# A change to a kernel

A Trainium2 kernel in raw Bass. Each change is traced through the code before it is run; then its result is given, and at the end why.

## The inputs

From the reference program:

~~~python
D_MODEL = 1024
BATCH = 1
SEQ = 256
DEPTH = 2
CTX_LEN = 256
GRID_W = 64
HEAD_DIM = 64
FOURIER_GROUPS = 6
FOURIER_WIDTH = FOURIER_GROUPS * HEAD_DIM
SWA_Q_HEADS = 8
SWA_KV_HEADS = 2
SWA_WIDTH = SWA_Q_HEADS * HEAD_DIM
WINDOW = 128
BLOCK = 128
CONV_WIDTH = 384
CONV_K = 3
DIFF_HEADS = 4
DIFF_V_DIM = 2 * HEAD_DIM
DIFF_WIDTH = DIFF_HEADS * DIFF_V_DIM
N_BRANCHES = 4
ROPE_BASE = 10000.0
NORM_EPS = 1e-6
NEG_INF = -1e30
IN_NAMES = ("a_x", "b_q", "b_k", "b_v", "c_x", "c_b", "c_c", "d_q", "d_k", "d_v",
            "z_a", "z_b", "z_c", "z_d", "m_g")
IN_SPLITS = (
    FOURIER_WIDTH,
    SWA_WIDTH, SWA_KV_HEADS * HEAD_DIM, SWA_KV_HEADS * HEAD_DIM,
    CONV_WIDTH, CONV_WIDTH, CONV_WIDTH,
    DIFF_HEADS * 2 * HEAD_DIM, DIFF_HEADS * 2 * HEAD_DIM, DIFF_WIDTH,
    FOURIER_WIDTH, SWA_WIDTH, CONV_WIDTH, DIFF_WIDTH,
    N_BRANCHES * D_MODEL,
)
IN_WIDTH = sum(IN_SPLITS)
kernel_name = "hybrid_fourier_swa_conv_diffattn_dit"
def setup_inputs(seed: int = 0) -> dict:
    key = jax.random.key(seed)
    ks = jax.random.split(key, 24)
    d = D_MODEL
    def nrm(k, shape, s):
        return jax.random.normal(k, shape, jnp.float32) * s
    return {
        "x": nrm(ks[0], (BATCH, SEQ, d), 1.0),
        "c": nrm(ks[1], (BATCH, d), 1.0),
        "ctx": nrm(ks[2], (BATCH, CTX_LEN, d), 1.0),
        "c_ctx": nrm(ks[3], (d,), 1.0),
        "norm_g": 1.0 + nrm(ks[4], (DEPTH, d), 0.02),
        "w_mod": nrm(ks[5], (DEPTH, d, 3 * d), 0.5 * d ** -0.5),
        "b_mod": nrm(ks[6], (DEPTH, 3 * d), 0.02),
        "w_in": nrm(ks[7], (DEPTH, d, IN_WIDTH), d ** -0.5),
        "q_norm_b": 1.0 + nrm(ks[8], (DEPTH, HEAD_DIM), 0.02),
        "k_norm_b": 1.0 + nrm(ks[9], (DEPTH, HEAD_DIM), 0.02),
        "sink_b": nrm(ks[10], (DEPTH, SWA_Q_HEADS), 0.5),
        "conv_w": nrm(ks[11], (DEPTH, CONV_K, CONV_WIDTH), CONV_K ** -0.5),
        "q_norm_d": 1.0 + nrm(ks[12], (DEPTH, HEAD_DIM), 0.02),
        "k_norm_d": 1.0 + nrm(ks[13], (DEPTH, HEAD_DIM), 0.02),
        "lam_q1": nrm(ks[14], (DEPTH, HEAD_DIM), 0.1),
        "lam_k1": nrm(ks[15], (DEPTH, HEAD_DIM), 0.1),
        "lam_q2": nrm(ks[16], (DEPTH, HEAD_DIM), 0.1),
        "lam_k2": nrm(ks[17], (DEPTH, HEAD_DIM), 0.1),
        "subln_d": 1.0 + nrm(ks[18], (DEPTH, DIFF_V_DIM), 0.02),
        "w_o_a": nrm(ks[19], (DEPTH, FOURIER_WIDTH, d), FOURIER_WIDTH ** -0.5),
        "w_o_b": nrm(ks[20], (DEPTH, SWA_WIDTH, d), SWA_WIDTH ** -0.5),
        "w_o_c": nrm(ks[21], (DEPTH, CONV_WIDTH, d), CONV_WIDTH ** -0.5),
        "w_o_d": nrm(ks[22], (DEPTH, DIFF_WIDTH, d), DIFF_WIDTH ** -0.5),
        "w_out": nrm(ks[23], (DEPTH, d, d), d ** -0.5),
    }
def setup_inputs(seed=0):
    import zlib
    import numpy as np
    out = dict(_drawn_inputs(seed))
    spreads = {}
    factors = {'norm_g': 6.379,
     'q_norm_b': 64.0,
     'k_norm_b': 64.0,
     'sink_b': 8.0,
     'q_norm_d': 64.0,
     'k_norm_d': 58.53,
     'lam_q1': 13.995,
     'lam_k1': 31.162,
     'lam_q2': 4.548,
     'lam_k2': 6.142,
     'subln_d': 64.0}
    for name, (base, spread) in spreads.items():
        noise = np.random.default_rng([zlib.crc32(name.encode()), seed]).standard_normal(out[name].shape)
        drawn = base * np.exp(spread * noise) if base else spread * noise
        out[name] = __import__('jax').numpy.asarray(drawn.astype(out[name].dtype))
    for name, factor in factors.items():
        out[name] = (out[name] * factor).astype(out[name].dtype)
    return out
~~~

## The kernel

This version passes the check below. Parts that the changes do not touch are left out, as marked.

~~~python
import math
from contextlib import ExitStack
import numpy as np
import concourse.bass as bass
from concourse import mybir
F32 = mybir.dt.float32
F32R = mybir.dt.float32r
ALU = mybir.AluOpType
ACT = mybir.ActivationFunctionType
AX = mybir.AxisListType
P = 128
D = 1024
KD = D // P
# ... lines 14 to 19 left out
FW, SW, KV, CW, DW = 384, 512, 128, 384, 512
# ... lines 21 to 24 left out
BIG = 2.0 ** 64
# ... lines 26 to 28 left out
COL = dict(zip(_NAMES, np.cumsum((0,) + _WIDTHS[:-1]).tolist()))
RAW = 4
HL = 4
# ... lines 32 to 36 left out
class Step:
    def __init__(self, kind, layer, *, branch=None, stream=None, part=None, g=None, kb=None, after=None,
                 turned=None, j=None, n=None, used=None, kt=None, gate=None, n_g=None, name=None, w=None,
# ... lines 40 to 46 stand in the diff
        self.name, self.w, self.toks, self.qk, self.root = name, w, toks, qk, root
        self.t, self.q, self.k, self.j0, self.x_uses = t, q, k, j0, x_uses
# ... lines 49 to 79 stand in the diff
        for stream in range(2 if layer == 0 else 1):
            for part in range(4):
# ... lines 82 to 84 left out
        turns = 4 if branch == "b" else 2
        periods = []
# ... lines 87 to 96 left out
def make_plan():
    p = Plan()
    turn_use = {}
    def w_in(layer, col):
        return ("w_in", layer, col, KD)
# ... lines 102 to 110 stand in the diff
                    if kind == "score":
# ... lines 112 to 117 stand in the diff
            kt = 3 if branch in "ac" else 4
# ... lines 119 to 179 stand in the diff
            for i in range(3):
                p.add("fourier_seq", layer, stream=s, i=i, after=after)
        after = p.uses
        for i in range(3):
            p.add("fourier_dim", layer, i=i, after=after)
        for i in range(3):
# ... lines 186 to 194 stand in the diff
            x_uses.append(s.uses[0])
    after = p.uses
# ... lines 197 to 203 stand in the diff
    steps = plan.steps
    with ExitStack() as ctx:
        def sb(name, shape, dt=F32):
            return ctx.enter_context(nc.sbuf_tensor(name, shape, dt))
        def sem(name):
            return ctx.enter_context(nc.semaphore(name))
        xT = sb("xT", [P, KD, TOK])
# ... lines 211 to 213 left out
        w_raw = sb("w_raw", [P, RAW, KD, P])
        w_hi = sb("w_hi", [P, HL, KD, P], F32R)
        w_lo = sb("w_lo", [P, HL, KD, P], F32R)
        qkv = sb("qkv", [P, 3, 4, TOK])
        y = sb("y", [P, 4, TOK])
        o_d = sb("o_d", [P, 4, TOK])
        g_hi = sb("g_hi", [P, 4, TOK], F32R)
        g_lo = sb("g_lo", [P, 4, TOK], F32R)
        prob = sb("prob", [P, 4, TOK])
        probT = sb("probT", [P, 2, 4, 256])
        gate_t = sb("gate_t", [P, 2, TOK])
        tA = sb("tA", [P, TOK])
        tB = sb("tB", [P, TOK])
        tC = sb("tC", [P, TOK])
        ident = sb("ident", [P, P])
        ones = sb("ones", [P, P])
# ... lines 230 to 233 left out
        vec = sb("vec", [P, V_ROWS])
        gains = sb("gains", [P, DEPTH, 4, HD])
# ... lines 236 to 241 stand in the diff
        ms = sb("ms", [P, 2, 4])
        rms = sb("rms", [P, 2, 4])
        minus_half = sb("minus_half", [P, 4])
        sm = sb("sm", [P, 32])
        sub_g = sb("sub_g", [P, DEPTH])
# ... lines 247 to 249 left out
        x_in = qkv[:, 0:2].rearrange("p a b t -> p (a b t)").rearrange("p (t d) -> p t d", d=D)
        sq_x = qkv[:, 0:2].rearrange("p a b t -> p (a b) t")
# ... lines 252 to 261 stand in the diff
        f_seq = qkv[:, 1:3].rearrange("p a b t -> p (a b) t")
        score_ps = ctx.enter_context(nc.psum_tensor("score_ps", [P, 4, TOK], F32))
        work_ps = ctx.enter_context(nc.psum_tensor("work_ps", [P, BANKS, TOK], F32))
# ... lines 265 to 271 stand in the diff
        const_landed = sem("const_landed")
        dft_landed = sem("dft_landed")
# ... lines 274 to 277 left out
        sil_ready = sem("sil_ready")
# ... lines 279 to 281 left out
        squares = sem("squares")
        half_set = sem("half_set")
        ms_ready = sem("ms_ready")
# ... lines 285 to 291 left out
        sq_ready = sem("sq_ready")
# ... lines 293 to 297 left out
        o_clamped = sem("o_clamped")
        o_normed = sem("o_normed")
# ... lines 300 to 306 left out
        dve_own = sem("dve_own")
        def full(eng, use):
            eng.wait_ge(bank_full[use % BANKS], use // BANKS + 1)
        def moved(eng, use):
            eng.wait_ge(bank_free[use % BANKS], use // BANKS + 1)
        def all_moved(eng, upto):
            for use in range(max(0, upto - BANKS), upto):
                moved(eng, use)
        def bank(use):
            return work_ps[:, use % BANKS]
# ... lines 317 to 320 left out
        def source(src):
            name, layer, col, kt = src
            w = a["w_in" if name == "heads" else name][layer].rearrange("(k p) n -> p k n", p=P)
            if name == "heads":
# ... lines 325 to 336 stand in the diff
        def _(sp):
# ... lines 338 to 352 stand in the diff
                for ap, c0, w in source(src):
                    sp.dma_start(w_raw[:, n % RAW, 0:src[3], c0:c0 + w], ap).then_inc(raw_landed[n % RAW], 16)
            for i in range(4):
                sp.wait_ge(row_out, i + 1)
                t, half = i // 2, i % 2
                sp.dma_start(out[0, t * P:(t + 1) * P, half * 512:(half + 1) * 512], prob[:, i]).then_inc(stored, 16)
            sp.wait_ge(stored, 64)
        @block.gpsimd
        def _(pool):
# ... lines 362 to 370 stand in the diff
                    nc.gpsimd.tensor_tensor(rms[:, r % 2, 0:n], ms[:, r % 2, 0:n], minus_half[:, 0:n],
                                            ALU.pow).then_inc(rms_ready, 1)
        @block.tensor
        def _(pe):
            def claim(use):
                if use >= BANKS:
                    moved(pe, use - BANKS)
            def done(ins, use):
                ins.then_inc(bank_full[use % BANKS], 1)
            def project(use, out_ap, tiles, hi, lo, cols, kt, weights_move=False, h_wait=None):
                claim(use)
                for k in range(kt):
                    if h_wait is not None:
# ... lines 384 to 395 left out
            for s in steps:
                L, u = s.layer, s.uses
                W = SEQ * streams(L)
                if s.tiles and s.kind != "conv":
                    pe.wait_ge(lo_ready, s.tiles[-1] + 1)
# ... lines 401 to 409 left out
                elif s.kind == "turn_x":
# ... lines 411 to 413 left out
                    for t in range(4):
                        last = nc.tensor.transpose(bank(u[0])[:, t * P:(t + 1) * P],
# ... lines 416 to 438 stand in the diff
                    for t in range(4):
                        last = nc.tensor.matmul(bank(u[1])[:, t * P:(t + 1) * P], ones[:], diag[:, t],
                                                start=True, stop=True)
# ... lines 442 to 448 stand in the diff
                                KD, True, wait)
                elif s.kind == "turn_qk":
# ... lines 451 to 456 left out
                elif s.kind in ("silu", "conv", "gate"):
                    for m, use in zip(s.tiles, u):
                        if s.kind == "conv":
                            pe.wait_ge(lo_ready, m + 1)
# ... lines 461 to 464 left out
                elif s.kind == "out":
                    project(u[0], bank(u[0])[:, 0:W], s.tiles, h_hi, h_lo, slice(0, W), KD,
                            h_wait=2 * KD * L + KD if s.j == 0 else None)
# ... lines 468 to 491 left out
                elif s.kind == "weigh":
# ... lines 493 to 503 left out
                    else:
                        for t in range(2):
                            for kb in range(s.kb):
                                last = nc.tensor.matmul(
                                    bank(u[0])[:, t * P:(t + 1) * P], probT[:, 0, kb, t * P:(t + 1) * P],
# ... lines 509 to 522 stand in the diff
                    claim(u[0])
# ... lines 524 to 544 left out
        def _(act):
            counts, last = {}, []
            def tick(ins, signal):
                counts[id(signal)] = counts.get(id(signal), 0) + 1
                ins.then_inc(signal, 1)
                last[:] = [signal, counts[id(signal)]]
            def free(ins, use):
                ins.then_inc(bank_free[use % BANKS], 1)
                last[:] = [bank_free[use % BANKS], use // BANKS + 1]
            def settle():
                if last:
# ... lines 556 to 569 stand in the diff
                act.dma_start(ap[:], c[name]).then_inc(const_landed, 16)
# ... lines 571 to 577 left out
            for i, name in enumerate(("q_norm_b", "k_norm_b", "q_norm_d", "k_norm_d")):
                for L in range(DEPTH):
                    c0 = (L * 4 + i) * HD
# ... lines 581 to 583 left out
            for ap, src in loads:
                act.dma_start(ap, src).then_inc(rows_landed, 16)
            def z_gate(s, use):
# ... lines 587 to 591 left out
                tick(nc.scalar.activation(g_hi[:, s.i, 0:W], tC[:, 0:W], ACT.Copy), g_hi_ready)
            for s in steps:
# ... lines 594 to 610 stand in the diff
                            moved(act, s.x_uses[k])
                        tick(nc.scalar.activation(sq_x[:, k], xT[:, k], ACT.Square), squares)
                    act.wait_ge(mod_ready, L + 1)
                    for k in range(KD):
                        act.wait_ge(scaled, KD * L + k + 1)
                        for st in range(2):
                            tick(nc.scalar.activation(mixed[:, k, wide(st)], mixed[:, k, wide(st)], ACT.Identity,
                                                 scale=amp[:, k, st:st + 1],
                                                 bias=modv[:, k, st:st + 1]), modulated)
# ... lines 620 to 626 stand in the diff
                                                      bank(use)[:, 0:256], ACT.Copy), use)
# ... lines 628 to 631 left out
                        act.wait_ge(ms_ready, s.root + i)
# ... lines 633 to 676 left out
                elif s.kind == "weigh":
                    full(act, u[0])
                    if s.branch == "b":
                        free(nc.scalar.activation(y[:, s.part, wide(s.stream)], bank(u[0])[:, 0:256], ACT.Copy), u[0])
                    else:
# ... lines 682 to 702 stand in the diff
                elif s.kind == "fourier_dim":
                    full(act, u[0])
                    free(nc.scalar.activation(y[:, s.i, 0:W], bank(u[0])[:, 0:W], ACT.Copy), u[0])
                elif s.kind == "merge" and s.branch == "a" and s.j == KD - 1:
                    full(act, u[0])
# ... lines 708 to 713 stand in the diff
        @block.vector
        def _(dve):
            counts, last = {}, []
            def tick(ins, signal):
                counts[id(signal)] = counts.get(id(signal), 0) + 1
                ins.then_inc(signal, 1)
                last[:] = [signal, counts[id(signal)]]
            def free(ins, use):
                ins.then_inc(bank_free[use % BANKS], 1)
                last[:] = [bank_free[use % BANKS], use // BANKS + 1]
            def settle():
                if last:
                    dve.wait_ge(*last)
            def link(ins):
                tick(ins, dve_own)
# ... lines 729 to 740 stand in the diff
                dve.wait_ge(h_hi_ready, count)
                tick(nc.vector.tensor_tensor(h_lo[:, k, 0:W], mixed[:, k, 0:W], h_hi[:, k, 0:W].bitcast(F32),
                                        ALU.subtract), h_lo_ready)
            def z_gate(s, use, y_ap):
                W = SEQ * streams(s.layer)
                dve.wait_ge(tanh_ready, s.z + 1)
                ins = nc.vector.scalar_tensor_tensor(tB[:, 0:W], th[:, 0:W], 1.0, bank(use)[:, 0:W], ALU.add, ALU.mult)
                free(ins, use)
                moved(dve, use)
                tick(nc.vector.tensor_tensor(tC[:, 0:W], tB[:, 0:W], y_ap, ALU.mult), gated)
# ... lines 751 to 756 stand in the diff
                    return
                s = waiting.pop()
# ... lines 759 to 766 left out
                else:
# ... lines 768 to 772 left out
                    for t in range(2):
                        ins = nc.vector.scalar_tensor_tensor(prob[:, t, 0:nk], prob[:, 2 + t, 0:nk],
# ... lines 775 to 777 left out
            for s in steps:
                L, u = s.layer, s.uses
# ... lines 780 to 788 stand in the diff
                    for i in range(2):
                        ins = nc.vector.tensor_tensor(tA[0:1, 128 * i:128 * i + 128].rearrange("p (l e) -> p l e", l=2),
# ... lines 791 to 811 left out
                    tick(nc.vector.scalar_tensor_tensor(sil[:].rearrange("p k s -> p s k"),
# ... lines 813 to 826 stand in the diff
                                                       g.unsqueeze(2).to_broadcast([P, KD, 2]),
                                                       ALU.add, ALU.mult), mod_ready)
                    else:
                        link(nc.vector.tensor_scalar(gatev[:], modv[:, 2 * KD:3 * KD, :], 0.25, None, ALU.mult))
                elif s.kind == "norm":
# ... lines 832 to 834 left out
                    for kd in range(4):
# ... lines 836 to 841 left out
                        for h in range(2):
                            ins = nc.vector.tensor_tensor(to[:, :, :, h], sn[:, :, :, h],
# ... lines 844 to 849 stand in the diff
                    tick(ins, ms_ready)
# ... lines 851 to 856 left out
                    for k in range(KD):
                        ins = nc.vector.tensor_tensor(mixed[:, k], xT[:, k], bank(u[1]), ALU.mult)
# ... lines 859 to 862 left out
                    free(nc.vector.tensor_copy(tB[:, 0:4], bank(u[1])[:, 0:4]), u[1])
                elif s.kind == "tokens" and s.name != "d_v":
# ... lines 865 to 872 stand in the diff
                        tick(nc.vector.tensor_scalar(ms[:, r % 2, 0:nh], tA[:, 0:nh], 1.0 / HD, EPS,
                                                ALU.mult, ALU.add), ms_ready)
# ... lines 875 to 923 left out
                elif s.kind == "merge":
# ... lines 925 to 930 left out
                    else:
# ... lines 932 to 934 left out
                        ins = nc.vector.tensor_tensor(mixed[:, s.j, 0:W], mixed[:, s.j, 0:W], tB[:, 0:W], ALU.add)
# ... lines 936 to 940 left out
                elif s.kind == "out":
                    full(dve, u[0])
                    for st in range(S):
                        ins = nc.vector.scalar_tensor_tensor(xT[:, s.j, wide(st)], bank(u[0])[:, wide(st)],
# ... lines 945 to 950 stand in the diff
                    if s.branch == "b" and s.stream == 0:
                        sv = score_ps[:].rearrange("p (e t) k -> p e t k", e=2)
                        for t, c0 in ((0, P), (1, 0)):
                            o = sv[:, :, t, c0:c0 + P]
                            ins = nc.vector.tensor_tensor(o, o, masks[:, t].unsqueeze(1).to_broadcast([P, 2, P]), ALU.add)
                        link(ins)
                    link(nc.vector.tensor_reduce(top, score_ps[:, :, 0:nk], AX.X, ALU.max))
                    if s.branch == "b":
                        c0 = 8 * L + 2 * s.part
# ... lines 960 to 967 left out
                    waiting.append(s)
                elif s.kind == "turn":
                    for i, use in enumerate(u):
                        if i % 2:
                            full(dve, use)
                            e, t = (i // 2, i % 2) if s.branch == "b" else (0, i)
# ... lines 974 to 989 stand in the diff
                                                     AX.X, ALU.add))
# ... lines 991 to 1004 left out
    norm = 1.0 / math.sqrt(SEQ * HD)
# ... lines 1006 to 1030 left out
    arrays, ins, consts = {}, {}, {}
# ... lines 1032 to 1034 left out
        ins[name] = nc.dram_tensor(f"in_{name}", v.shape, mybir.dt.from_np(v.dtype), kind="ExternalInput").ap()
# ... lines 1036 to 1042 left out
~~~

## The check

Each version is built for the chip and then run in the instruction-level simulator with its race detector on. The run must end, and the outputs must be finite and agree with the reference within bounds. A version can fail by a data race, a semaphore race, a deadlock, NaN or inf, wrong values, a read of memory that it has not written, or a refusal by the build. The simulator fills memory that was never written with NaN and refuses most reads of bytes that still belong to an earlier tile.

## Change 1, to the kernel above

~~~diff
--- before.py
+++ after.py
@@ -40,7 +40,7 @@
                  toks=None, qk=None, root=None, t=None, q=None, k=None, j0=None, x_uses=None, i=None,
                  z=None, before=None, weighed=None, half=None):
         self.kind, self.layer = kind, layer
-        self.tiles, self.mods, self.uses, self.first_tile, self.ahead = [], [], [], 0, 0
+        self.tiles, self.uses, self.first_tile = [], [], 0
         self.branch, self.stream, self.part, self.g, self.kb = branch, stream, part, g, kb
         self.after, self.turned, self.weighed, self.before = after, turned, weighed, before
         self.j, self.n, self.used, self.kt, self.gate, self.n_g = j, n, used, kt, gate, n_g
@@ -49,31 +49,19 @@
         self.i, self.z, self.half = i, z, half
 class Plan:
     def __init__(self):
-        self.steps, self.raw, self.split_raw, self.last_use = [], [], [], []
-        self.uses = self.groups = self.qk = self.roots = self.z = self.gates = self.mod_tiles = 0
-    def add(self, kind, layer, sources=(), mods=(), uses=1, **kw):
+        self.steps, self.tiles, self.last_use = [], [], []
+        self.uses = self.groups = self.qk = self.roots = self.z = self.gates = self.normed = 0
+    def add(self, kind, layer, sources=(), uses=1, **kw):
         s = Step(kind, layer, **kw)
         s.uses = list(range(self.uses, self.uses + uses))
         self.uses += uses
-        s.first_tile = len(self.split_raw)
-        for i, src in enumerate(mods):
-            s.mods.append(len(self.raw))
-            last = i == len(mods) - 1
-            self.raw.append((src, None, ("use", s.uses[0]) if last else ("tile", self.mod_tiles + 1)))
-            self.mod_tiles += not last
+        s.first_tile = len(self.tiles)
         for i, src in enumerate(sources):
-            s.tiles.append(len(self.split_raw))
-            self.split_raw.append(len(self.raw))
-            self.raw.append((src, s.tiles[-1], None))
+            s.tiles.append(len(self.tiles))
+            self.tiles.append(src)
             self.last_use.append(s.uses[i] if kind == "conv" else s.uses[-1])
         self.steps.append(s)
         return s
-    def look_ahead(self):
-        barrier = len(self.raw) + RAW
-        for s in reversed(self.steps):
-            s.ahead = min(s.first_tile + HL, sum(n < barrier for n in self.split_raw))
-            if s.mods:
-                barrier = s.mods[0] + RAW
     def attention(self, branch, layer):
         after = self.uses
         groups = []
@@ -102,9 +90,14 @@
     def merge_phase(layer, branch, index, periods):
         n_g = p.z
         merges = []
-        for j in range(KD):
-            for k in range(len(periods) * j // KD, len(periods) * (j + 1) // KD):
-                for kind, uses, group in periods[k]:
+        for j in range(KD + 1):
+            lo, hi = (len(periods) - 1) * j // KD, (len(periods) - 1) * (j + 1) // KD
+            if layer:
+                lo, hi = (j // 2, j // 2 + 1) if j % 2 == 0 else (0, 0)
+            elif j == KD:
+                hi = len(periods)
+            for period in periods[lo:hi] if periods else []:
+                for kind, uses, group in period:
                     s = p.add(kind, layer, uses=uses, **group)
                     if kind == "turn":
                         turn_use[s.g] = s.uses[-1]
@@ -112,6 +105,8 @@
                         s.turned = turn_use.get(s.g - 1)
                     if kind == "weigh":
                         s.after = turn_use[s.g] + 1
+            if j == KD:
+                break
             s = p.add("gate", layer, [w_in(layer, COL["m_g"] + index * D + j * P)], j=j,
                       n=p.gates, used=merges[-2] if j >= 2 else None)
             p.gates += 1
@@ -119,61 +114,77 @@
             m = p.add("merge", layer, [("w_o_" + branch, layer, j * P, kt)], j=j, kt=kt,
                       branch=branch, n=s.n, gate=s.uses[0], n_g=n_g)
             merges.append(m.uses[0])
-    def tokens(layer, name, w, src, toks, waiting):
-        s = p.add("tokens", layer, src, uses=len(toks), name=name, w=w, toks=toks, qk=p.qk,
-                  root=p.roots)
-        if name != "d_v":
-            p.qk += len(toks)
-            p.roots += len(toks)
-        for t in waiting:
-            p.add("turn_qk", layer, **t)
-        if name == "d_v":
-            return []
-        return [dict(name=name, w=w, t=t, q=s.qk + i) for i, t in enumerate(toks)]
+    waiting = []
+    def turn_waiting(layer, left, in_use=None):
+        while len(waiting) > left:
+            s = p.add("turn_qk", layer, **waiting.pop(0))
+            if in_use is not None:
+                s.first_tile = in_use
+    def tokens(layer, name, w, src, toks):
+        first = len(p.tiles)
+        for t in toks:
+            last = p.uses
+            s = p.add("tokens", layer, src if t == toks[0] else [], name=name, w=w, t=t, qk=p.qk, root=p.roots)
+            s.tiles, s.first_tile = [first, first + 1], first
+            if name != "d_v":
+                waiting.append(dict(name=name, w=w, t=t, q=p.qk))
+                p.qk += 1
+                p.roots += 1
+            turn_waiting(layer, 2, first if t != toks[-1] else None)
+        p.last_use[first] = p.last_use[first + 1] = last
+    def modulation(layer, j0, n):
+        for w in range(n // 2):
+            p.add("mod", layer, [("w_mod", layer, (j0 + 2 * w + i) * P, KD) for i in range(2)], w=w)
+        p.add("mod_turn", layer, j0=j0, n=n)
     p.add("rows", 0, uses=3)
     for k in range(KD):
         p.add("turn_x", 0, k=k)
-    p.add("mod", 0, mods=[("w_mod", 0, j * P, KD) for j in range(16)], j0=0, n=16)
+    modulation(0, 0, 16)
     x_uses = None
     for layer in range(DEPTH):
         both = layer == 0
         p.add("norm", layer, uses=2, root=p.roots, after=p.uses, x_uses=x_uses)
         p.roots += 1
-        waiting = []
         for name in ("d_q", "d_k", "d_v"):
             toks = list(range(4 if both or name != "d_q" else 2))
             for w in range(2):
                 c0 = COL[name] + 2 * P * w
-                waiting = tokens(layer, name, w, [w_in(layer, c0), w_in(layer, c0 + P)], toks, waiting)
+                tokens(layer, name, w, [w_in(layer, c0), w_in(layer, c0 + P)], toks)
+        turn_waiting(layer, 0)
         for i in range(3):
             p.add("conv", layer, [w_in(layer, COL[x] + i * P) for x in ("c_x", "c_c", "c_b", "z_c")],
                   uses=4, i=i, z=p.z, before=p.steps[-1].uses[1] if i else None)
             p.z += 1
         merge_phase(layer, "c", 2, p.attention("d", layer))
-        p.add("d_norm", layer, uses=4 if both else 2, root=p.roots)
-        p.roots += 4 if both else 2
-        waiting = []
+        def d_root(toks):
+            p.add("d_root", layer, uses=0, toks=toks, root=p.roots, n=p.normed, after=p.uses)
+            p.roots += len(toks)
+            p.normed += len(toks)
+            return [dict(t=t, n=p.normed - len(toks) + i) for i, t in enumerate(toks)]
+        turns = d_root([0, 1])
         for w in range(3):
             toks = list(range(4 if both or w == 2 else 2))
             if w < 2:
                 src = [("heads", layer, COL["b_q"] + (2 * w + i) * HD, KD) for i in range(2)]
             else:
                 src = [w_in(layer, COL["b_k"]), w_in(layer, COL["b_v"])]
-            waiting = tokens(layer, "b_q" if w < 2 else "b_k", w, src, toks, waiting)
+            tokens(layer, "b_q" if w < 2 else "b_k", w, src, toks)
+            for t in turns:
+                p.add("d_turn", layer, **t)
+            turns = d_root([2, 3]) if both and w == 0 else []
         for i in range(4):
             p.add("silu", layer, [w_in(layer, COL["z_d"] + i * P)], i=i, z=p.z)
             p.z += 1
-            if i == 1:
-                for t in waiting:
-                    p.add("turn_qk", layer, **t)
+            turn_waiting(layer, 0)
         merge_phase(layer, "d", 3, p.attention("b", layer))
         weighed = [s for s in p.steps if s.kind == "weigh"][-1].uses[0]
         for i in range(4):
+            if i == 2:
+                assert len(p.tiles) % HL == 0
+                p.add("fourier_in", layer, [w_in(layer, COL["a_x"] + n * P) for n in range(3)],
+                      uses=4 if both else 2, weighed=weighed)
             p.add("silu", layer, [w_in(layer, COL["z_b"] + i * P)], i=i, z=p.z)
             p.z += 1
-        for i in range(3):
-            p.add("fourier_in", layer, [w_in(layer, COL["a_x"] + i * P)],
-                  uses=4 if both else 2, i=i, weighed=weighed)
         after = p.uses
         merge_phase(layer, "b", 1, [])
         for s in range(2 if both else 1):
@@ -186,9 +197,9 @@
             p.add("silu", layer, [w_in(layer, COL["z_a"] + i * P)], i=i, z=p.z)
             p.z += 1
         merge_phase(layer, "a", 0, [])
-        p.add("mod", layer, mods=[("w_mod", layer, j * P, KD) for j in range(16, 24)], j0=16, n=8)
+        modulation(layer, 16, 8)
         if both:
-            p.add("mod", 1, mods=[("w_mod", 1, j * P, KD) for j in range(16)], j0=0, n=16)
+            modulation(1, 0, 16)
         x_uses = []
         for j in range(KD):
             s = p.add("out", layer, [("w_out", layer, j * P, KD)], j=j)
@@ -197,7 +208,6 @@
     for t in range(2):
         for half in range(2):
             p.add("turn_out", 1, t=t, half=half, after=after)
-    p.look_ahead()
     return p
 def hybrid_backbone(nc, a, c, out):
     plan = make_plan()
@@ -236,6 +246,7 @@
         tail = sb("tail", [P, 18])
         c_th = sb("c_th", [P, 16])
         sil = sb("sil", [P, KD, 2])
+        sil4 = sb("sil4", [P, KD, 4], F32R)
         modv = sb("modv", [P, 24, 2])
         amp = sb("amp", [P, KD, 2])
         gatev = sb("gatev", [P, KD, 2])
@@ -252,10 +263,11 @@
         vec_rows = prob[0:V_ROWS, 0, 0:P]
         row = prob[0:1, 1:3].rearrange("p a t -> p (a t)")
         lam_rows = probT[0:1, 0, 0:2].rearrange("p a t -> p (a t)").rearrange("p (i l e) -> p i l e", i=4, l=2)
+        mod_rows = prob[0:4].rearrange("p a t -> p (a t)")
         diag = tA[:].rearrange("p (t q) -> p t q", t=4)
         conv_x = probT[:, 0, 0:2].rearrange("p a t -> p (a t)")
         conv_u = prob[:, 0:2].rearrange("p a t -> p (a t)")[:, 0:2 * 258].rearrange("p (s t) -> p s t", s=2)
-        qn = o_d[:, 0:2].rearrange("p a t -> p (a t)").rearrange("p (r n) -> p r n", n=256)
+        qn = prob[:, 2:4].rearrange("p a t -> p (a t)").rearrange("p (r n) -> p r n", n=256)
         sq, th = gate_t[:, 0], gate_t[:, 1]
         dft_seq = probT[:, 0].rearrange("p k t -> p (k t)").rearrange("p (a n) -> p a n", a=2)
         u_a = qT
@@ -265,7 +277,7 @@
         raw_landed = [sem(f"raw_landed{i}") for i in range(RAW)]
         bank_full = [sem(f"bank_full{i}") for i in range(BANKS)]
         bank_free = [sem(f"bank_free{i}") for i in range(BANKS)]
-        mod_read = sem("mod_read")
+        sq_summed = sem("sq_summed")
         hi_ready = sem("hi_ready")
         lo_ready = sem("lo_ready")
         x_landed = sem("x_landed")
@@ -325,12 +337,12 @@
                 return [(w[:, :, col:col + HD], 0, HD), (w[:, :, col + 4 * HD:col + 5 * HD], HD, HD)]
             return [(w[:, :, col:col + P], 0, P)]
         landed_at, per_slot = [], [0] * RAW
-        for n, (src, _, _) in enumerate(plan.raw):
+        for n, src in enumerate(plan.tiles):
             per_slot[n % RAW] += 16 * len(source(src))
             landed_at.append(per_slot[n % RAW])
         def raw_wait(eng, n):
             eng.wait_ge(raw_landed[n % RAW], landed_at[n])
-        dft_before = {plan.split_raw[s.tiles[0]]: s.weighed for s in steps if s.kind == "fourier_in" and s.i == 0}
+        dft_before = {s.tiles[-1] + 1: s.weighed for s in steps if s.kind == "fourier_in"}
         turn_of = {s.q: s.uses[0] for s in steps if s.kind == "turn_qk"}
         block = ctx.enter_context(nc.Block())
         @block.sync
@@ -338,15 +350,9 @@
             for t in range(4):
                 src = a["x"][0] if t < 2 else a["ctx"][0]
                 sp.dma_start(x_in[:, t], src[(t % 2) * P:(t % 2 + 1) * P, :]).then_inc(x_landed, 16)
-            for n, (src, m, _) in enumerate(plan.raw):
+            for n, src in enumerate(plan.tiles):
                 if n >= RAW:
-                    _, m_old, read = plan.raw[n - RAW]
-                    if m_old is not None:
-                        sp.wait_ge(lo_ready, m_old + 1)
-                    elif read[0] == "use":
-                        full(sp, read[1])
-                    else:
-                        sp.wait_ge(mod_read, read[1])
+                    sp.wait_ge(lo_ready, n - RAW + 1)
                 if n in dft_before:
                     full(sp, dft_before[n])
                     sp.dma_start(dft_seq, c["dft_seq"]).then_inc(dft_landed, 16)
@@ -362,9 +368,9 @@
             nc.gpsimd.memset(minus_half[:], -0.5).then_inc(half_set, 1)
             pool.wait_ge(half_set, 1)
             for s in steps:
-                if s.kind not in ("norm", "tokens", "d_norm") or (s.kind == "tokens" and s.name == "d_v"):
+                if s.kind not in ("norm", "tokens", "d_root") or s.name == "d_v":
                     continue
-                for i in range(1 if s.kind == "norm" else len(s.uses)):
+                for i in range(len(s.toks) if s.kind == "d_root" else 1):
                     r = s.root + i
                     n = 2 if s.kind == "tokens" and s.name == "b_k" else 4
                     pool.wait_ge(ms_ready, r + 1)
@@ -416,23 +422,27 @@
                                                    x_in[:, t, s.k * P:(s.k + 1) * P], ident[:])
                     done(last, u[0])
                 elif s.kind == "mod":
-                    pe.wait_ge(sil_ready, 1)
+                    pe.wait_ge(sil_ready, 2)
                     claim(u[0])
-                    for i, n in enumerate(s.mods):
-                        raw_wait(pe, n)
-                        for k in range(KD):
-                            last = nc.tensor.matmul(bank(u[0])[:, 2 * i:2 * i + 2], w_raw[:, n % RAW, k, :],
-                                                    sil[:, k, :], start=(k == 0), stop=(k == KD - 1))
-                        if i < len(s.mods) - 1:
-                            last.then_inc(mod_read, 1)
+                    m = s.tiles[0] % HL
+                    for k in range(KD):
+                        for w in (w_hi, w_lo):
+                            last = nc.tensor.matmul(bank(u[0])[0:4, 0:256], sil4[:, k, :], w[:, m:m + 2, k, :],
+                                                    start=(k == 0 and w is w_hi), stop=(k == KD - 1 and w is w_lo))
+                    done(last, u[0])
+                elif s.kind == "mod_turn":
+                    all_moved(pe, u[0])
+                    claim(u[0])
+                    for i in range(s.n):
+                        last = nc.tensor.transpose(bank(u[0])[:, 4 * i:4 * i + 4], mod_rows[:, i * P:(i + 1) * P],
+                                                   ident[0:4, 0:4])
                     done(last, u[0])
                 elif s.kind == "norm":
-                    pe.wait_ge(squares, KD * (L + 1))
+                    pe.wait_ge(sq_summed, L + 1)
                     claim(u[0])
                     for t in range(4):
-                        for k in range(KD):
-                            last = nc.tensor.matmul(bank(u[0])[:, t:t + 1], sq_x[:, k, t * P:(t + 1) * P],
-                                                    ones[:, 0:1], start=(k == 0), stop=(k == KD - 1))
+                        last = nc.tensor.matmul(bank(u[0])[:, t:t + 1], sq_x[:, 0, t * P:(t + 1) * P],
+                                                ones[:, 0:1], start=True, stop=True)
                     done(last, u[0])
                     claim(u[1])
                     pe.wait_ge(diag_ready, L + 1)
@@ -442,7 +452,7 @@
                     done(last, u[1])
                 elif s.kind in ("tokens", "fourier_in"):
                     n = P * len(s.tiles)
-                    for t, use in enumerate(u):
+                    for t, use in enumerate(u, s.t or 0):
                         wait = 2 * KD * L if first_h[L] else None
                         first_h[L] = False
                         project(use, bank(use)[:, 0:n], s.tiles, h_hi, h_lo, slice(t * P, (t + 1) * P),
@@ -509,14 +519,13 @@
                                     v_tok[:, tb + kb, s.part * P:(s.part + 1) * P],
                                     start=(kb == 0), stop=(kb == s.kb - 1))
                     done(last, u[0])
-                elif s.kind == "d_norm":
-                    for t, use in enumerate(u):
-                        claim(use)
-                        pe.wait_ge(o_normed, (4 if L else 0) + t + 1)
-                        for i in range(4):
-                            last = nc.tensor.transpose(bank(use)[:, i * P:(i + 1) * P],
-                                                       o_d[:, t, i * P:(i + 1) * P], ident[:])
-                        done(last, use)
+                elif s.kind == "d_turn":
+                    claim(u[0])
+                    pe.wait_ge(o_normed, s.n + 1)
+                    for i in range(4):
+                        last = nc.tensor.transpose(bank(u[0])[:, i * P:(i + 1) * P],
+                                                   o_d[:, s.t, i * P:(i + 1) * P], ident[:])
+                    done(last, u[0])
                 elif s.kind == "fourier_seq":
                     all_moved(pe, s.after)
                     pe.wait_ge(dft_landed, 16 * (L + 1))
@@ -556,14 +565,13 @@
                     act.wait_ge(*last)
             split = [0]
             def split_hi(upto):
-                while split[0] < min(upto, len(plan.split_raw)):
+                while split[0] < min(upto, len(plan.tiles)):
                     m = split[0]
-                    n = plan.split_raw[m]
-                    kt = plan.raw[n][0][3]
-                    raw_wait(act, n)
+                    kt = plan.tiles[m][3]
+                    raw_wait(act, m)
                     if m >= HL:
                         full(act, plan.last_use[m - HL])
-                    tick(nc.scalar.activation(w_hi[:, m % HL, 0:kt], w_raw[:, n % RAW, 0:kt], ACT.Copy), hi_ready)
+                    tick(nc.scalar.activation(w_hi[:, m % HL, 0:kt], w_raw[:, m % RAW, 0:kt], ACT.Copy), hi_ready)
                     split[0] += 1
             for ap, name in ((ident, "ident"), (dft_dim, "dft_dim"),
                              (rope, "rope"), (masks, "masks")):
@@ -594,17 +602,21 @@
                 L, u = s.layer, s.uses
                 settle()
                 W = SEQ * streams(L)
-                split_hi(s.ahead)
+                split_hi(s.first_tile + HL)
                 if s.kind == "rows":
                     act.wait_ge(lam_sums, 1)
                     tick(nc.scalar.activation(lam_tmp[:, 4:8], lam_tmp[:, 0:4], ACT.Exp), lam_exp)
                     act.wait_ge(vec_ready, 1)
                     tick(nc.scalar.activation(c_th[:], vec[:, V_C:V_C + 16], ACT.Tanh, scale=0.5), c_tanh)
+                elif s.kind == "mod":
+                    full(act, u[0])
+                    free(nc.scalar.activation(mod_rows[:, 256 * s.w:256 * (s.w + 1)], bank(u[0])[0:4, 0:256],
+                                              ACT.Copy), u[0])
                 elif s.kind == "turn_x":
                     full(act, u[0])
                     free(nc.scalar.activation(xT[:, s.k], bank(u[0]), ACT.Copy), u[0])
                 elif s.kind == "norm":
-                    for k in range(KD):
+                    for k in range(0 if L == 0 else KD - 1, KD):
                         if L == 0:
                             all_moved(act, s.after)
                         else:
@@ -620,7 +632,7 @@
                         act.wait_ge(modulated, 2 * (KD * L + k + 1))
                         tick(nc.scalar.activation(h_hi[:, k], mixed[:, k], ACT.Copy), h_hi_ready)
                 elif s.kind == "tokens":
-                    for i, (use, t) in enumerate(zip(u, s.toks)):
+                    for i, (use, t) in enumerate(((u[0], s.t),)):
                         full(act, use)
                         if s.name == "d_v":
                             free(nc.scalar.activation(v_tok[:, t, s.w * 256:(s.w + 1) * 256],
@@ -682,21 +694,21 @@
                         free(nc.scalar.activation(
                             o_d[:, 2 * s.stream:2 * s.stream + 2, s.part * P:(s.part + 1) * P],
                             bank(u[0])[:, 0:256].rearrange("p (t e) -> p t e", t=2), ACT.Copy), u[0])
-                elif s.kind == "d_norm":
-                    all_moved(act, u[0])
-                    for t in range(len(u)):
-                        act.wait_ge(ms_ready, s.root + t)
-                        act.wait_ge(o_clamped, (4 if L else 0) + t + 1)
-                        tick(nc.scalar.activation(sq, (tB, tC)[t % 2][:], ACT.Square, scale=1.0 / BIG ** 0.5), sq_ready)
-                    for t, use in enumerate(u):
-                        full(act, use)
-                        free(nc.scalar.activation(y[:, :, t * P:(t + 1) * P],
-                                                  bank(use).rearrange("p (i q) -> p i q", i=4),
-                                                  ACT.Copy, scale=sub_g[:, L:L + 1]), use)
+                elif s.kind == "d_root":
+                    all_moved(act, s.after)
+                    for i, t in enumerate(s.toks):
+                        act.wait_ge(ms_ready, s.root + i)
+                        act.wait_ge(o_clamped, s.n + i + 1)
+                        tick(nc.scalar.activation(sq, (tB, tC)[i][:], ACT.Square, scale=1.0 / BIG ** 0.5), sq_ready)
+                elif s.kind == "d_turn":
+                    full(act, u[0])
+                    free(nc.scalar.activation(y[:, :, s.t * P:(s.t + 1) * P],
+                                              bank(u[0]).rearrange("p (i q) -> p i q", i=4),
+                                              ACT.Copy, scale=sub_g[:, L:L + 1]), u[0])
                 elif s.kind == "fourier_in":
                     for t, use in enumerate(u):
                         full(act, use)
-                        free(nc.scalar.activation(u_a[:, t, s.i * P:(s.i + 1) * P], bank(use)[:, 0:P], ACT.Copy), use)
+                        free(nc.scalar.activation(u_a[:, t, 0:FW], bank(use)[:, 0:FW], ACT.Copy), use)
                 elif s.kind == "fourier_seq":
                     full(act, u[0])
                     free(nc.scalar.activation(f_seq[:, 3 * s.stream + s.i], bank(u[0]), ACT.Copy), u[0])
@@ -708,6 +720,9 @@
                     for k in range(KD):
                         act.wait_ge(mixed_ready, KD * L + k + 1)
                         tick(nc.scalar.activation(h_hi[:, k, 0:W], mixed[:, k, 0:W], ACT.Copy), h_hi_ready)
+                elif s.kind == "out" and L == 0 and s.j:
+                    moved(act, u[0] - 1)
+                    tick(nc.scalar.activation(sq_x[:, s.j - 1], xT[:, s.j - 1], ACT.Square), squares)
                 elif s.kind == "turn_out":
                     full(act, u[0])
                     tick(nc.scalar.activation(prob[:, 2 * s.t + s.half], bank(u[0]), ACT.Copy), row_out)
@@ -729,12 +744,11 @@
                 settle()
             split = [0]
             def split_lo(upto):
-                while split[0] < min(upto, len(plan.split_raw)):
+                while split[0] < min(upto, len(plan.tiles)):
                     m = split[0]
-                    n = plan.split_raw[m]
-                    kt = plan.raw[n][0][3]
+                    kt = plan.tiles[m][3]
                     dve.wait_ge(hi_ready, m + 1)
-                    tick(nc.vector.tensor_tensor(w_lo[:, m % HL, 0:kt], w_raw[:, n % RAW, 0:kt],
+                    tick(nc.vector.tensor_tensor(w_lo[:, m % HL, 0:kt], w_raw[:, m % RAW, 0:kt],
                                             w_hi[:, m % HL, 0:kt].bitcast(F32), ALU.subtract), lo_ready)
                     split[0] += 1
             def h_lo_part(k, count, W):
@@ -751,6 +765,11 @@
                 dve.wait_ge(g_hi_ready, s.z + 1)
                 tick(nc.vector.tensor_tensor(g_lo[:, s.i, 0:W], tC[:, 0:W], g_hi[:, s.i, 0:W].bitcast(F32),
                                         ALU.subtract), g_lo_ready)
+            def add_square(layer, k):
+                dve.wait_ge(squares, KD * layer + k + 1)
+                tick(nc.vector.tensor_tensor(sq_x[:, 0], sq_x[:, 0], sq_x[:, k], ALU.add),
+                     sq_summed if k == KD - 1 else dve_own)
+                settle()
             waiting = []
             def normalise():
                 if not waiting:
@@ -780,9 +799,9 @@
                 settle()
                 S = streams(L)
                 W = SEQ * S
-                split_lo(s.ahead)
-                if s.kind in ("turn", "merge", "d_norm", "silu"):
+                if s.kind != "weigh":
                     normalise()
+                split_lo(s.first_tile + HL)
                 if s.kind == "rows":
                     dve.wait_ge(rows_landed, 16 * 19)
                     lam_v = lam_rows.rearrange("p (a b) l e -> p a b l e", b=2)
@@ -813,14 +832,20 @@
                                                    c_th[:].rearrange("p (s k) -> p s k", s=2), 1.0,
                                                    vec[:, V_C:V_C + 16].rearrange("p (s k) -> p s k", s=2),
                                                    ALU.add, ALU.mult), sil_ready)
-                elif s.kind == "mod":
+                    settle()
+                    link(nc.vector.tensor_copy(sil4[:, :, 0:2], sil[:]))
+                    tick(nc.vector.tensor_tensor(sil4[:, :, 2:4], sil[:], sil4[:, :, 0:2].bitcast(F32),
+                                                 ALU.subtract), sil_ready)
+                elif s.kind == "mod_turn":
                     full(dve, u[0])
                     bias = vec[:, V_BMOD + 24 * L + s.j0:V_BMOD + 24 * L + s.j0 + s.n]
-                    ins = nc.vector.scalar_tensor_tensor(
-                        modv[:, s.j0:s.j0 + s.n, :], bank(u[0])[:, 0:2 * s.n].rearrange("p (j s) -> p j s", s=2), 0.5,
-                        bias.unsqueeze(2).to_broadcast([P, s.n, 2]), ALU.mult, ALU.add)
-                    free(ins, u[0])
+                    sums_v = tA[:, 0:2 * s.n].rearrange("p (j s) -> p j s", s=2)
+                    free(nc.vector.tensor_reduce(sums_v, bank(u[0])[:, 0:4 * s.n].rearrange("p (j a s) -> p j s a", a=2, s=2),
+                                                 AX.X, ALU.add), u[0])
                     moved(dve, u[0])
+                    link(nc.vector.scalar_tensor_tensor(modv[:, s.j0:s.j0 + s.n, :], sums_v, 0.5,
+                                                        bias.unsqueeze(2).to_broadcast([P, s.n, 2]),
+                                                        ALU.mult, ALU.add))
                     if s.j0 == 0:
                         g = vec[:, V_NORM + KD * L:V_NORM + KD * (L + 1)]
                         tick(nc.vector.scalar_tensor_tensor(amp[:], modv[:, KD:2 * KD, :], 1.0,
@@ -844,6 +869,8 @@
                                                           gv[:, :, 1 - h].unsqueeze(1).to_broadcast([P, 2, 2, 16]),
                                                           ALU.mult)
                     link(ins)
+                    for k in range(1 if L == 0 else KD - 1, KD):
+                        add_square(L, k)
                     full(dve, u[0])
                     r = s.root
                     ins = nc.vector.tensor_scalar(ms[:, r % 2], bank(u[0])[:, 0:4], 1.0 / D, EPS, ALU.mult, ALU.add)
@@ -865,8 +892,7 @@
                     nh = 2 if s.name == "b_k" else 4
                     n = nh * HD
                     kd = KINDS.index(s.name)
-                    for i, (use, t) in enumerate(zip(u, s.toks)):
-                        q, r = s.qk + i, s.root + i
+                    for use, t, q, r in ((u[0], s.t, s.qk, s.root),):
                         dve.wait_ge(sq_ready, r - L)
                         link(nc.vector.tensor_reduce(tA[:, 0:nh], sq[:, 0:n].rearrange("p (h e) -> p h e", e=HD),
                                                      AX.X, ALU.add))
@@ -945,6 +971,9 @@
                                                              gatev[:, s.j, st:st + 1], xT[:, s.j, wide(st)],
                                                              ALU.mult, ALU.add)
                     free(ins, u[0])
+                    if L == 0 and s.j >= 2:
+                        settle()
+                        add_square(1, s.j - 1)
                 elif s.kind == "score":
                     nk = s.kb * P
                     dve.wait_ge(scores_done, s.g + 1)
@@ -974,16 +1003,16 @@
                             free(nc.vector.tensor_copy(
                                 probT[:, e, 0:s.kb, t * P:(t + 1) * P],
                                 bank(use)[:, 0:s.kb * P].rearrange("p (k q) -> p k q", k=s.kb)), use)
-                elif s.kind == "d_norm":
+                elif s.kind == "d_root":
                     def clamp(t):
                         tick(nc.vector.tensor_scalar((tB, tC)[t % 2][:], o_d[:, t], BIG, -BIG, ALU.min, ALU.max),
                              o_clamped)
-                    all_moved(dve, u[0])
-                    clamp(0)
-                    for t in range(len(u)):
-                        r = s.root + t
+                    all_moved(dve, s.after)
+                    clamp(s.toks[0])
+                    for i, t in enumerate(s.toks):
+                        r = s.root + i
                         dve.wait_ge(sq_ready, r - L)
-                        if t + 1 < len(u):
+                        if i + 1 < len(s.toks):
                             clamp(t + 1)
                             settle()
                         link(nc.vector.tensor_reduce(tA[:, 0:4], sq.rearrange("p (h e) -> p h e", e=P),
~~~

### Trace

1. Hunks in order.
- Step/Plan: `mods`, `ahead`, `raw`, `split_raw` and `look_ahead` go; one `tiles` list remains.
- `merge_phase`: runs to `KD + 1`, with the last period after the last merge.
- `tokens`: one step per token tile, with turns lagging by two.
- `modulation`: `mod` windows plus `mod_turn`; `d_norm` becomes `d_root`/`d_turn`; `fourier_in` handles three tiles at once, earlier.
- Buffers: new `sil4` and `mod_rows` (prob partitions 0-3); `qn` moves from `o_d` to `prob[:, 2:4]`; `sq_summed` replaces `mod_read`.
- SP: one ring wait; dft load keyed on the tile after the fourier tiles.
- PE, ACT, DVE, pool: the matching bodies; squares are now summed on DVE, layer 1's partly inside `out`.

2. Tile counts. `w[:, m:m + 2, k, :]` needs m of at most 2, so an even m (0 or 2) fits. The first modulation takes tiles 0-15. Layer 0 then adds 12 token tiles (28), 12 conv (40), merge 16 (56), b tokens 6 (62), silu 4 (66), merge 16 (82), silu 2 (84). 84 % 4 = 0, so the assert holds and the fourier tiles 84, 85, 86 take slots 0-2. Then silu 2 (89), merge 16 (105), z_a 3 (108), merge 16 (124): `modulation(0,16,8)` starts at slot 0. It ends at 132, the next modulation at 148, out at 156. Layer 1 reaches 156 + 66 + 2 = 224, again a multiple of 4. Every `mod` pair and token pair starts on an even slot.

3. Ring and prefetch. SP waits `lo_ready >= n - RAW + 1` before refilling a slot; `w_lo` of tile n-4 is computed after `hi_ready`, so both readers have finished. Can `split_hi(s.first_tile + HL)` wait on the future? At first tile f it needs `last_use` up to f-1. A token step keeps `first_tile = first`, so it needs only earlier groups. A turn inside a group gets `in_use = first`; after the group's last token it gets first+2 and needs `last_use[first] = last`, the token just issued on PE. `d_root` and `d_turn` come after complete groups. No cycle.

4. Does the dft load block SP wrongly? `dft_before` has key 87. SP stops there for `full(sp, weighed)`, the last b weigh. That weigh step has first_tile 82 and asks for tiles through 85; tile 87 is first asked for by `fourier_in` (84 + 4 = 88), after the weigh. PE has finished reading `probT[:, 0]` when the bank is full.

5. `mod`. PE waits `sil_ready` 2: DVE ticks once for `sil`, settles, links the copy of the high part, and ticks after the residual. Columns 0:4 of `sil4` are therefore written. The output is `bank[0:4, 0:256]`, 1 KiB, inside one bank; start only at k=0 with `w_hi`, stop at k=7 with `w_lo`. Both operands are F32R, written through F32R outputs. ACT copies window w to `256*w`; w=7 ends at 2048 = 4*512, the row's length.

6. Is `mod_rows` complete when `mod_turn` transposes it? `all_moved(pe, u[0])` covers the last BANKS uses; earlier windows were waited on through `claim`. Outputs are `[128, 4]` at columns 4i, 64 at most. Column order is (hi s0, hi s1, lo s0, lo s1), and `(j a s) -> p j s a` adds the a pair. `tA` gets 32 floats; its last PE reader, `diag`, precedes the full bank. `moved` orders the reduce before the next DVE op, and the link orders `modv` before `amp`.

7. What else lives in prob then? At the start, `vec_rows` and `row` are used in `rows`; `sil_ready` comes at the end of the shown DVE body there, and the `mod` bank is full only after PE's earlier reads. At the second modulation, PE has passed every attention turn. Between modulation(0,16) and modulation(1,0), ACT rewrites prob only after a `mod` matmul that follows the transposes on PE, whose matmuls complete in program order, as the Trainium skill states (TensorE page).

8. `qn` in `prob[:, 2:4]`: 1024 floats, four slots of 256. Conv uses `prob[:, 0:2]`, disjoint. Before b tokens, DVE passes `all_moved` and evacuates odd turns, so PE's reads of old probabilities are done. All `turn_qk` steps are flushed before either attention. The slot-reuse wait stands in left-out lines; with a lag of two, the turn of q-4 is issued before token q, so such a wait can be met.

9. Square sums. Layer 0: ACT makes eight squares, DVE adds k=1..7, and k=7 ticks `sq_summed` to 1. Layer 1: at out j=1 ACT waits `moved(u[0]-1)`, the use of out j=0, and squares `xT[:, 0]`; j=7 squares k=6. DVE at j=2 adds k=1 on `squares >= 10`: eight from layer 0 plus k=0,1, and ACT's j=2 makes k=1. j=7 adds k=6. The norm makes and adds k=7, and `sq_summed` reaches 2. DVE frees its out bank before waiting, so there is no circle. `sq_x` overlays `u_a` and `f_seq`; ACT itself evacuated `fourier_dim`, so PE's reads have ended.

10. `d_root`/`d_turn`. Counts: layer 0 n=0 and 2, layer 1 n=4. ACT reads `(tB, tC)[i]`; DVE writes `(tB, tC)[t % 2]` for t=0,1 and 2,3: the same buffers. `sq_ready >= r - L` counts one square per non-norm root in step order on both engines. Pool iterates `s.toks` in that order too. PE's `o_normed >= n + 1` is met by the DVE `d_root` before the turn. The second root's `all_moved` covers only uses of earlier steps. `sq` overlays `gate_t[:, 0]`: ACT waits for `o_clamped`, ticked on DVE after the merges. `o_d` no longer overlaps `qn`, which closes the interleaving with b tokens.

11. Periods. `attention` is mostly left out. Layer 0 takes all periods whatever the length. Layer 1 takes five, indices 0-4; with one stream and four parts, four groups plus a drain fit. This rests on unseen lines. `normalise` at every step but `weigh` handles the pending score before any new one, and its ACT input comes from the score step.

12. `fourier_in`: 384 columns fit a bank and land in `u_a[:, t, 0:FW]`; PE's last reads of qT precede the full bank. `all_moved(pe, s.after)` plus claims cover the evacuations. Space grows by 128 bytes; semaphores stay equal in number.

13. No fault stands. The riskiest access is layer 1's squares written into `sq_x` during layer 0's `out`, closed by `moved(act, u[0] - 1)` and ACT's own evacuation of `fourier_dim`. The residual doubt lies in the unseen period list and qn wait. The forecast is a pass.

Verdict before the run: it passes the check (chance of passing: 82 in 100).

### Result

The version passed the check.

## Why change 1 passed

A near version deadlocked:

~~~text
DeadlockException: Deadlock detected!
simulate(): machine quiescent with 18 timeline(s) still parked — deadlock:
  core 0 I-10046: parked on SemWait { wait: SyncWait { sync_type: semaphore, id: 102, ant_name: Some("raw_landed2"), wait_mode: sem_ge_imm, wait_value: Some(656), wait_reg: None }, receive_overhead_ns: 4 }
  core 0 I-12786: parked on SemWait { wait: SyncWait { sync_type: semaphore, id: 126, ant_name: Some("squares"), wait_mode: sem_ge_imm, wait_value: Some(10), wait_reg: None }, receive_overhead_ns: 7 }
[cut]
~~~

From that version to this one:

~~~diff
--- before.py
+++ after.py
@@ -617,5 +617,5 @@
                     free(nc.scalar.activation(xT[:, s.k], bank(u[0]), ACT.Copy), u[0])
                 elif s.kind == "norm":
-                    for k in range(KD):
+                    for k in range(0 if L == 0 else KD - 1, KD):
                         if L == 0:
                             all_moved(act, s.after)
@@ -721,4 +721,7 @@
                         act.wait_ge(mixed_ready, KD * L + k + 1)
                         tick(nc.scalar.activation(h_hi[:, k, 0:W], mixed[:, k, 0:W], ACT.Copy), h_hi_ready)
+                elif s.kind == "out" and L == 0 and s.j:
+                    moved(act, u[0] - 1)
+                    tick(nc.scalar.activation(sq_x[:, s.j - 1], xT[:, s.j - 1], ACT.Square), squares)
                 elif s.kind == "turn_out":
                     full(act, u[0])
~~~

The easiest place to break is layer 1's square sum inside layer 0's `out`. At `s.j` = 2 DVE runs `add_square(1, 1)`, which waits `squares` >= 8*1 + 1 + 1 = 10. In this version ACT supplies that count: eight ticks from the first norm, the ninth at `s.j` = 1, the tenth at `s.j` = 2, each after `moved(act, u[0] - 1)`. DVE frees the earlier bank before it waits. The norm then adds only k = 7.

In the near version ACT made layer 1's squares only in `norm`. Before it reaches `norm`, ACT runs `split_hi(s.first_tile + HL)` at the head of every `out` step too: `out` 7's tile is 155, so there it asks for tiles through 158. DVE, parked in `out` 2 (tile 150), had made low parts through 153. SP's `sp.wait_ge(lo_ready, n - RAW + 1)` therefore lets tiles through 157 land. Tile 158 uses slot 2. It is that slot's fortieth tile, and tile 58 is a two-DMA head load, so it needs 16*41 = 656.

That is the printed wait on `raw_landed2`; the other is `squares` >= 10. Only ACT calls `raw_wait` in the code shown, so the parked waiter is likely ACT. The cycle rule comes from the code and the message.

On a chip. No chip run of this version is shown, and a pass in the simulator leaves that open.

The trace in hindsight. The forecast was right. Step 9 decided it: its tally, "`squares >= 10`: eight from layer 0 plus k=0,1", is exactly the wait that the near run left parked. Step 9's reason, "DVE frees its out bank before waiting, so there is no circle", is true of the bank but incomplete: the near version's circle went through `split_hi`, the ring wait and `lo_ready`, which the step did not follow. Step 8's slot-reuse wait and step 11's period list rested on left-out lines; the pass settles both for the simulator only.

To carry over. When work is moved into earlier steps on one engine, check that the engine feeding it makes each count in the same or an earlier step, including the weight prefetch that runs at the head of every step.
